# A change to a kernel

A Trainium2 kernel in raw Bass. Each change is traced through the code before it is run; then its result is given, and at the end why.

## The inputs

From the reference program:

~~~python
D_MODEL = 1024
BATCH = 1
SEQ = 256
DEPTH = 2
PLE_DIM = 256
ROPE_THETA = 10000.0
EPS = 1e-6
NEG_INF = -1e30
HEAD_DIM = 64
A_HEADS = 8
A_KV_GROUPS = 2
A_CMP_LEN = 32
A_CMP_STRIDE = 16
A_CMP_HIDDEN = 256
A_SEL_LEN = 64
A_TOPK = 16
A_WINDOW = 512
A_Q_CHUNK = 128
A_FORCE_BONUS = 1e4
B_HEADS = 8
B_KV_HEADS = 2
B_WINDOW = 128
B_BLOCK = 128
C_HEADS = 8
C_Q_RANK = 256
C_KV_RANK = 256
C_NOPE = 64
C_ROPE = 32
C_V = 64
C_Q_BLOCK = 128
D_FF = int(math.ceil(8 * D_MODEL / 3 / 256)) * 256
A_Q = A_HEADS * HEAD_DIM
A_KV = A_KV_GROUPS * HEAD_DIM
A_GATES = A_HEADS * 3
B_Q = B_HEADS * HEAD_DIM
B_KV = B_KV_HEADS * HEAD_DIM
IN_SIZES = (A_Q, A_KV, A_KV, A_KV, A_KV, A_KV, A_KV, A_GATES, B_Q, B_KV, B_KV, C_Q_RANK, C_KV_RANK, C_ROPE)
IN_COLS = sum(IN_SIZES)
A_OUT = A_HEADS * HEAD_DIM
B_OUT = B_HEADS * HEAD_DIM
C_OUT = C_HEADS * C_V
MEM_LEN = 256
CONV_WIDTH = 4
SSD_D_INNER = D_MODEL
SSD_HEAD_DIM = 64
SSD_HEADS = SSD_D_INNER // SSD_HEAD_DIM
SSD_GROUPS = 2
def setup_inputs(seed=0):
    out = dict(first_inputs(seed))
    for name, value in second_inputs(seed + 1).items():
        if name != "x":
            out[name + "_2"] = value
    return out
def setup_inputs(seed=0):
    import zlib
    import numpy as np
    out = dict(_drawn_inputs(seed))
    spreads = {}
    factors = {'a_cmp_pos_k': 5.27,
     'b_sinks': 5.005,
     'c_q_norm': 5.286,
     'c_kv_norm': 3.265,
     'ple_norm': 3.438,
     'norm_xattn_2': 8.0,
     'norm_mem_2': 8.0,
     'norm_ffn_2': 7.651,
     'norm_final_2': 8.698,
     'ssd_conv_b_2': 3.256,
     'ssd_norm_2': 4.419,
     'ml_conv_b_2': 4.407,
     'ml_i_bias_2': 64.0,
     'ml_norm_2': 7.428,
     'hgrn_lb_logits_2': 8.0,
     'hgrn_norm_2': 6.205}
    for name, (base, spread) in spreads.items():
        noise = np.random.default_rng([zlib.crc32(name.encode()), seed]).standard_normal(out[name].shape)
        drawn = base * np.exp(spread * noise) if base else spread * noise
        out[name] = __import__('jax').numpy.asarray(drawn.astype(out[name].dtype))
    for name, factor in factors.items():
        out[name] = (out[name] * factor).astype(out[name].dtype)
    return out
~~~

## The kernel

This version passes the check below. Parts that the changes do not touch are left out, as marked.

~~~python
from contextlib import ExitStack, contextmanager
import numpy as np
import concourse.bass as bass
from concourse import mybir
F32 = mybir.dt.float32
F32R = mybir.dt.float32r
I32 = mybir.dt.int32
U32 = mybir.dt.uint32
ALU = mybir.AluOpType
ACT = mybir.ActivationFunctionType
AX = mybir.AxisListType.X
P = 128
D = 1024
KT = D // P
T = 256
# ... lines 16 to 19 left out
HD = 64
BLK = 512
CHUNK_BLOCKS = 4
CHUNK = BLK * CHUNK_BLOCKS
ARENA = 28600
SLOTS = 8
BATCHES = 20
N_CMP = (T - 32) // 16 + 1
# ... lines 28 to 43 left out
    at, out = 0, {}
# ... lines 45 to 74 left out
        self.eng, self.sem, self.n = eng, sem, 0
# ... lines 76 to 83 left out
class Linear:
    def __init__(self, k, n, chunk0, group0):
        self.k, self.n, self.chunk0, self.group0 = k, n, chunk0, group0
    def chunk_ends(self, block):
        return block % CHUNK_BLOCKS == CHUNK_BLOCKS - 1 or block == self.k * self.n - 1
class Split:
    HIGH_SLOTS = 3
    def __init__(self, k, ph, start, without=0, quarters=False, ready={}):
        self.k, self.ph, self.quarters = k, ph, quarters
        self.first, self.last = ph.first_chunk + len(ready), k.next_chunk - without
# ... lines 94 to 98 left out
    def chunk_high(self, act, v):
        k, c = self.k, v - self.first
        k.wait_chunk(act, v)
        if c >= self.HIGH_SLOTS and v not in self.home:
            old = v - self.HIGH_SLOTS
            act.wait_ge(k.ring_free[old % SLOTS], k.uses_before(old) + 1)
        act.activation(self.high_of(v), k.ring[:, v % SLOTS, :], ACT.Copy).then_inc(self.ph.sem("chunk_high"), 1)
    def chunk_low(self, dve, v):
        k, c = self.k, v - self.first
        dve.wait_ge(self.ph.sem("chunk_high"), c + 1)
        whole = k.ring[:, v % SLOTS, :]
# ... lines 110 to 119 left out
    def quarter(self, i):
        return slice(i * BLK, (i + 1) * BLK)
    def quarters_high(self, act, quarters):
        for i in quarters:
            if i == 0:
                self.k.wait_chunk(act, self.first)
            whole = self.k.ring[:, self.first % SLOTS, :]
# ... lines 127 to 129 left out
    def quarters_low(self, dve, quarters):
        for i in quarters:
# ... lines 132 to 136 left out
            dve.tensor_tensor(self.k.ring_low[slot][:, cols], self.k.ring[:, slot, cols], self.high[:, 0, cols].bitcast(F32), ALU.subtract
# ... lines 138 to 153 left out
    def upto(self, part, lin, n, ahead):
        end = min(lin.chunk0 + -(-(n + 1) * lin.k // CHUNK_BLOCKS) + ahead, self.last)
        begin, self.done[part] = self.done[part], max(end, self.done[part])
        return range(begin, end)
    def parts(self, v, block):
        cols = slice(block % CHUNK_BLOCKS * BLK, (block % CHUNK_BLOCKS + 1) * BLK)
# ... lines 160 to 176 left out
    def sem(self, what):
        if what not in self.sems:
            self.sems[what] = self.kern.nc.alloc_semaphore(name=f"{self.name}_{what}_{self.kern.n_phases}")
        return self.sems[what]
# ... lines 181 to 198 left out
class Kernel:
    def __init__(self, nc, dram, stack):
# ... lines 201 to 205 left out
        def sb(name, shape, dt=F32):
            return stack.enter_context(nc.sbuf_tensor(name, shape, dt))
# ... lines 208 to 210 left out
        self.ring, ring_offset = sb_placed("ring", [P, SLOTS, CHUNK])
# ... lines 212 to 215 left out
        self.ident = sb("ident", [P, P])
# ... lines 217 to 234 left out
        self.ring_free = [stack.enter_context(nc.semaphore(f"ring_free{s}")) for s in range(SLOTS)]
# ... lines 236 to 288 left out
    def load_ahead(self, sp, ph, first=None, end=None):
        end = self.next_chunk if end is None else end
        for v in range(ph.first_chunk if first is None else first, end):
# ... lines 292 to 304 left out
            sp.wait_ge(self.ring_free[s], uses)
            sp.dma_start(self.ring[:, s, :], self.dram["stream"][source]
                         ).then_inc(self.ring_full[s], 16)
        if self.layer is not None and end == CHUNKS_1:
            for a in range(max(CHUNKS_1 + SLOTS, VIRTUAL_1), VIRTUAL_1 + SLOTS):
                s = a % SLOTS
                sp.wait_ge(self.ring_free[s], (self.layer + 1) * USES_1[s])
                sp.dma_start(self.ring[:, s, :], self.dram["stream"][(self.layer + 1) * CHUNKS_1 + (a - VIRTUAL_1)]
                             ).then_inc(self.ring_full[s], 16)
    def linear_tok(self, pe, ph, lin, xT, widths=None, split=None, turned=None, between={}):
        for n in range(lin.n):
            self.linear_group(pe, ph, lin, xT, False, widths, split, n, turned, between)
    def linear_T(self, pe, ph, lin, xT, split=None, turned=None, between={}):
        for n in range(lin.n):
            self.linear_group(pe, ph, lin, xT, True, None, split, n, turned, between)
    def linear_group(self, pe, ph, lin, xT, feature_major, widths, split, n, turned=None, between={}):
# ... lines 321 to 324 left out
        for k in range(lin.k):
# ... lines 326 to 330 left out
            v = lin.chunk0 + block // CHUNK_BLOCKS
# ... lines 332 to 335 left out
            else:
                if block % CHUNK_BLOCKS == 0:
                    self.wait_chunk(pe, v)
                passes = [(xT, self.ring[:, v % SLOTS, (block % CHUNK_BLOCKS) * BLK:(block % CHUNK_BLOCKS + 1) * BLK])]
            if feature_major:
                for f in range(4):
                    for i, (x, w) in enumerate(passes):
                        last = pe.matmul(self.ps[:, 2 * pair + f // 2, (f % 2) * T:(f % 2 + 1) * T],
                                         w[:, f * P:(f + 1) * P], x[:, k, :], start=(k == 0 and i == 0 and f % 2 == 0),
                                         stop=(k == lin.k - 1 and i == len(passes) - 1 and f % 2 == 1),
                                         skip_group_check=True)
# ... lines 347 to 352 left out
            if lin.chunk_ends(block) and k < lin.k - 1:
                last.then_inc(self.ring_free[v % SLOTS], 1)
        last.then_inc(ph.sem("pair_done"), 1)
    def linear_piece(self, pe, ph, lin, x, n, ks, fs, turned, done, toks=slice(0, T), frees=None, first=None, after=0):
# ... lines 357 to 362 left out
        for k in ks:
# ... lines 364 to 366 left out
            v = lin.chunk0 + block // CHUNK_BLOCKS
            self.wait_chunk(pe, v)
            w = self.ring[:, v % SLOTS, block % CHUNK_BLOCKS * BLK:(block % CHUNK_BLOCKS + 1) * BLK]
            for f in fs:
                last = pe.matmul(self.ps[:, 2 * pair + f // 2, (f % 2) * T + toks.start:(f % 2) * T + toks.stop], w[:, f * P:(f + 1) * P],
                                 x[:, k, toks], start=(k == 0 and f % 2 == 0), stop=(k == lin.k - 1 and f % 2 == 1), skip_group_check=True)
            if frees and lin.chunk_ends(block) and k < lin.k - 1:
                last.then_inc(self.ring_free[v % SLOTS], 1)
        if ks[-1] == lin.k - 1 and done:
            last.then_inc(ph.sem(done), 1)
    def take(self, eng, ph, lin, n, release=True):
# ... lines 378 to 380 left out
        if release and lin.chunk_ends(block):
            eng.sem_inc(self.ring_free[(lin.chunk0 + block // CHUNK_BLOCKS) % SLOTS], 1)
        pair = g % 2
        return self.ps[:, 2 * pair:2 * pair + 2, :], ph.sem(f"pair_free{pair}")
    def keep_busy(self, pe, bank, count):
        for _ in range(count):
            pe.matmul(self.ps[:, bank, 0:2 * P], self.ident[:], self.causal[:], start=True, stop=True)
    def transposes(self, pe, ph, name, groups, banks):
        for i, group in enumerate(groups):
            if i >= len(banks):
                pe.wait_ge(ph.sem(f"{name}_copied"), i - len(banks) + 1)
            for src, col in group:
                p, f = src.shape[0], int(np.prod(src.shape[1:]))
                last = pe.transpose(self.ps[0:f, banks[i % len(banks)], col:col + p], src, self.ident[0:p, 0:p])
# ... lines 395 to 400 left out
    def rstd_vector_before(self, dve, ph, link, ss, ms, width, tag=""):
        ins = dve.tensor_scalar(ms, ss, 1.0 / width, EPS, ALU.mult, ALU.add)
        ins.then_inc(ph.sem("mean_ready" + tag), 1)
    def rstd_scalar(self, act, ph, link, ms, y, tag="", turn=1):
        act.wait_ge(ph.sem("mean_ready" + tag), turn)
        act.activation(y, ms, ACT.Sqrt).then_inc(ph.sem("rough_ready" + tag), 1)
    def rstd_vector_after(self, dve, ph, link, ms, y, t, tag="", turn=1):
# ... lines 408 to 413 left out
class Turned:
    def __init__(self, ph, sources, parts, diag=None, tag="mix_"):
# ... lines 416 to 421 left out
    def turn(self, pe):
# ... lines 423 to 426 left out
        for j in range(self.groups):
            if j >= 4:
                pe.wait_ge(self.split_ready, 2 * (j - 4) + 2)
            for i in (2 * j, 2 * j + 1):
                tile, f = self.sources[i // KT][0], i % KT
                for m in range(MT):
                    out, x = self.bank(i)[:, m * P:(m + 1) * P], tile[:, m, f * P:(f + 1) * P]
                    if self.diag is None:
                        last = pe.transpose(out, x, self.kern.ident[:])
# ... lines 436 to 449 left out
class Norm(Turned):
    def __init__(self, ph, x, gain, parts, diag, junk=None, tag="norm_", stat=0):
        super().__init__(ph, [(x, gain)], parts, diag[:, 0:MT * P].rearrange("p (m t) -> p m t", m=MT), tag)
        self.ph, self.x, self.tag = ph, x, tag
# ... lines 454 to 460 left out
    def statistics(self, dve, link):
# ... lines 462 to 465 left out
        for m in range(MT):
            dve.tensor_scalar(self.diag[:, m, :], self.kern.ident[:], self.y[:, m:m + 1], None, ALU.mult).then_inc(self.diag_ready, 1)
class LateNorm:
    HALF = KT // 2
    def __init__(self, ph, x, gain, parts, junk, tag, stat=0):
        self.ph, self.kern, self.x, self.gain, self.high, self.low, self.junk, self.tag = ph, ph.kern, x, gain, parts[0], parts[1], junk, tag
# ... lines 472 to 478 left out
    def turn(self, pe, half):
        pe.wait_ge(self.x_added, half + 1)
        for i in self.tiles(half):
            for m in range(MT):
                last = pe.transpose(self.bank(i)[:, m * P:(m + 1) * P], self.x[:, m, i * P:(i + 1) * P], self.kern.ident[:])
# ... lines 484 to 508 left out
class TileNorm:
    HALF = KT // 2
    def __init__(self, ph, x, gain, whole, junk, tag, stat):
        self.ph, self.kern, self.x, self.gain, self.whole, self.junk, self.tag = ph, ph.kern, x, gain, whole, junk, tag
# ... lines 513 to 517 left out
        at = (i % 2) * T + m * P
# ... lines 519 to 521 left out
    def turn(self, pe, m, half):
        pe.wait_ge(self.x_added, 2 * m + half + 1)
        for i in self.tiles(half):
            last = pe.transpose(self.bank(i, m), self.x[:, m, i * P:(i + 1) * P], self.kern.ident[:])
# ... lines 526 to 531 left out
    def half_squares(self, act, half):
        act.wait_ge(self.x_added, half + 1)
        cols = slice(half * BLK, (half + 1) * BLK)
# ... lines 535 to 552 left out
    def finish(self, dve, link, m):
        one = slice(m, m + 1)
# ... lines 555 to 575 left out
def constants_phase(k):
    with k.phase("constants") as ph:
# ... lines 578 to 587 left out
        with k.engines(ph) as block:
            @block.sync
            def _(sp):
# ... lines 591 to 594 left out
                for s in range(SLOTS):
                    sp.dma_start(k.ring[:, s, :], k.dram["stream"][s]).then_inc(k.ring_full[s], 16)
# ... lines 597 to 599 left out
            def _(pool):
                link = Chain(pool, ph.sem("pool_chain"))
                for tile, value in ((k.ident, 0.0), (k.ones, 1.0), (k.causal, 0.0), (k.band, 0.0),
# ... lines 603 to 610 left out
                select(k.ident[:], ALU.not_equal, 1.0, 0, [[-1, P]], 1)
# ... lines 612 to 660 left out
class Tiles1:
    def __init__(self, k):
# ... lines 663 to 687 left out
        self.win, _ = k.at(ARENA - 32 * 4 * N_CMP, 32, 4 * N_CMP)
# ... lines 689 to 696 left out
        self.hid, self.hid2 = self.kvcT[:, 0, :], self.kvcT[:, 1, :]
# ... lines 698 to 702 left out
        self.hidT, b = k.in_hT(b, 2, 4, N_CMP)
# ... lines 704 to 712 left out
def project_phase(k, z):
    with k.phase("project") as ph:
# ... lines 715 to 723 left out
        n4 = 4 * N_CMP
# ... lines 725 to 727 left out
        with k.engines(ph) as block:
            @block.sync
            def _(sp):
                k.load_ahead(sp, ph, end=gates.chunk0)
                if k.layer == 0:
                    sp.dma_start(k.gain_row[:], k.dram["gain_rows"][0]).then_inc(ph.sem("gain_loaded"), 16)
                k.load_ahead(sp, ph, gates.chunk0)
# ... lines 735 to 737 left out
            def _(pe):
# ... lines 739 to 752 left out
                def turn_heads(first, count):
                    def turn(pe):
                        pe.wait_ge(ph.sem("rotated"), 3)
                        for i in range(first, first + count):
                            if i >= 2:
                                pe.wait_ge(ph.sem("heads_copied"), i - 1)
                            for src, col in jobs[i]:
                                last = pe.transpose(k.ps[:, 6 + i % 2, col:col + P], src, k.ident[:])
# ... lines 761 to 770 left out
            def _(pool):
                pool.memset(z.win[0:HD, :, 2 * N_CMP:n4], 0.0).then_inc(ph.sem("windows_padded"), 1)
                pool.memset(z.win[HD:P, :, 0:2 * N_CMP], 0.0).then_inc(ph.sem("windows_padded"), 1)
            @block.vector
            def _(dve):
# ... lines 776 to 818 left out
                for g in range(2):
                    steps = z.kvcT[:, g, :].rearrange("p (n s) -> p s n", s=16)
                    for a in range(2):
                        for kv in range(2):
                            rows, at = slice(HD * kv, HD * kv + HD), (2 * kv + g) * N_CMP
                            dve.tensor_tensor(z.win[rows, 16 * a:16 * a + 16, at:at + N_CMP], steps[rows, :, a:a + N_CMP],
                                              bc(pos[rows, 16 * a:16 * a + 16].unsqueeze(2), [HD, 16, N_CMP]), ALU.add)
# ... lines 826 to 858 left out
    def __init__(self, q, key, value, n_keys, scale, out, mask, coef=None, sink=None, add=False):
        self.q, self.key, self.value, self.n_keys, self.scale, self.out = q, key, value, n_keys, scale, out
        self.mask, self.coef, self.sink, self.add = mask, coef, sink, add
        self.key_tiles = [(i, min(P, n_keys - i)) for i in range(0, n_keys, P)]
    def per_group(self, ap):
        return ap.rearrange("p (g h) -> p g h", g=2)
BOUND = 1.0e38
def mixed_attention_phase(k, z, batches):
    nb = len(batches)
    probs, probsT, sums, nmax = z.probs, z.probsT, z.sum, z.nmax
    with k.phase("attention") as ph:
        w1, qup, kvup = ph.linear("cmp_w1", grouped=False), ph.linear("q_up"), ph.linear("kv_up")
# ... lines 871 to 877 stand in the diff
        branch_low_at = k.ring_low[branch % SLOTS]
        halves = [slice(CHUNK // 2, CHUNK), slice(0, CHUNK // 2)]
        def scores_ps(b):
            return k.ps[:, 2 * (b % 2):2 * (b % 2) + 2, :].rearrange("p a (h n) -> p (a h) n", h=2)
        def out_ps(b):
            return k.ps[:, 6, 0:T]
        def up_bank(i):
            return shared if i < 5 else spare
        def turn_bank(i):
            return shared if i in (4, 6) else spare
        def turn_of(i):
            return (z.qC, z.qcT, z.kC, z.kcT)[i % 4 // 2 * 2:][:2] + ((0, 2, 0, 2, 1, 3, 1, 3)[i],)
        with k.engines(ph) as block:
            @block.sync
            def _(sp):
                k.load_ahead(sp, ph)
# ... lines 894 to 899 stand in the diff
                pool.wait_ge(ph.sem("up_copied"), 3)
                x1, x2 = z.qC[:, :, :, HD:HD + 16], z.qC[:, :, :, HD + 16:96]
                shape = [P, MT, 8, 16]
                c, s = bc(cos.unsqueeze(2), shape), bc(sin.unsqueeze(2), shape)
                link.note(pool.tensor_tensor(z.t3, x1, s, ALU.mult))
                link(pool.tensor_tensor(z.t4, x2, s, ALU.mult))
                link.note(pool.tensor_tensor(x1, x1, c, ALU.mult))
                link(pool.tensor_tensor(x2, x2, c, ALU.mult))
                link.note(pool.tensor_tensor(x1, x1, z.t4, ALU.subtract))
                link(pool.tensor_tensor(x2, x2, z.t3, ALU.add))
                pool.sem_inc(ph.sem("queries_rotated"), 1)
                pool.wait_ge(ph.sem("hidden_done"), 1)
                pool.tensor_copy(z.kC[:, :, :, HD:96], bc(z.kpr.unsqueeze(2), [P, MT, 8, 32])).then_inc(ph.sem("keys_roped"), 1)
            @block.tensor
            def _(pe):
# ... lines 915 to 927 left out
                def turn(b):
# ... lines 929 to 934 left out
                    for i, (k0, n) in enumerate(bt.key_tiles):
                        for h in range(4):
                            last = pe.transpose(k.ps[0:n, 4 + i, h * P:(h + 1) * P], probs[:, b % 3, h, k0:k0 + n], k.ident[:])
# ... lines 938 to 941 left out
                    if b >= 1:
                        pe.wait_ge(ph.sem("out_copied"), b)
                    for pair in ((0, 2), (1, 3)):
                        for i in range(len(bt.key_tiles)):
                            for h in pair:
                                v, n = bt.value(h, i), bt.key_tiles[i][1]
                                base, at = HD * (h // 2), h % 2
                                last = pe.matmul(out_ps(b)[base:base + HD, at * P:(at + 1) * P], v, probsT[0:n, b % 2, i, h, :],
                                                 start=(i == 0), stop=(i == len(bt.key_tiles) - 1))
                    last.then_inc(ph.sem("out_ready"), 1)
                def hidden(first, count):
                    for step in range(first, first + count):
# ... lines 954 to 961 stand in the diff
                        last.then_inc(ph.sem("hidden_done"), 1)
                def query_up(i):
                    if i == 0:
                        k.wait_chunk(pe, qup.chunk0)
                    if i >= 1:
                        pe.wait_ge(ph.sem("up_copied"), i)
                    w = k.ring[:, qup.chunk0 % SLOTS, :]
                    if i < 2:
                        for j in range(2):
                            last = pe.matmul(up_bank(i), z.cT[:, j, i * P:(i + 1) * P], w[:, j * BLK:(j + 1) * BLK], start=(j == 0), stop=(j == 1))
                    else:
                        for m in range(MT):
                            for j in range(2):
                                last = pe.matmul(up_bank(i)[:, m * T:(m + 1) * T], z.cT[:, j, m * P:(m + 1) * P],
                                                 w[:, (2 + j) * BLK:(2 + j) * BLK + T], start=(j == 0), stop=(j == 1))
                    last.then_inc(ph.sem("up_done"), 1)
                def key_up(i):
                    n, m = divmod(i - 3, 2)
                    if i == 3:
                        k.wait_chunk(pe, kvup.chunk0)
# ... lines 982 to 988 stand in the diff
                    for j in range(2):
                        last = pe.matmul(up_bank(i), z.cT[:, 2 + j, m * P:(m + 1) * P], w[:, (2 * n + j) * BLK:(2 * n + j + 1) * BLK],
# ... lines 991 to 1004 stand in the diff
                    for g in range(2):
                        for j in range(2):
                            last = pe.matmul(spare[0:N_CMP, P + g * HD:P + (g + 1) * HD], z.hidT[:, j, 2 + g, :], w2v[:, j, :],
                                             start=(j == 0), stop=(j == 1))
                    last.then_inc(ph.sem("compressed_done"), 1)
                def turn_heads(i):
                    if i == 0:
                        pe.wait_ge(ph.sem("queries_rotated"), 1)
                        pe.wait_ge(ph.sem("up_copied"), 7)
                        pe.wait_ge(ph.sem("keys_roped"), 1)
                    elif i < 4:
                        pe.wait_ge(ph.sem("c_copied"), i)
# ... lines 1017 to 1019 left out
                    for a in range(2):
                        for m in range(MT):
                            last = pe.transpose(turn_bank(i)[0:96, a * T + m * P:a * T + (m + 1) * P], src[:, m, 2 * j + a, :], k.ident[:])
                    last.then_inc(ph.sem("c_turned"), 1)
                scores(0)
                scores(1)
                hidden(0, 8)
                for b in range(nb):
                    if b + 2 < nb:
                        scores(b + 2)
                    if 1 <= b <= 3:
                        query_up(b - 1)
                    if 4 <= b <= 5:
                        key_up(b - 1)
                    if 12 <= b <= 13:
                        turn_heads(2 * b - 21)
                    turn(b)
                    if b >= 1:
# ... lines 1038 to 1048 stand in the diff
                    if 9 <= b <= 11:
                        turn_heads(b - 9)
                    if 12 <= b <= 13:
                        turn_heads(2 * b - 20)
                    if b == 14:
                        turn_heads(7)
                values(nb - 1)
            @block.vector
            def _(dve):
                link = Chain(dve, ph.sem("dve_chain"))
                def mask(b):
                    bt = batches[b]
                    dve.wait_ge(ph.sem("scores_ready"), b + 1)
# ... lines 1062 to 1094 left out
                    if bt.coef is not None:
                        link(dve.tensor_tensor(bt.per_group(s), bt.per_group(s), bt.coef, ALU.mult))
                    p = probs[:, b % 3, :, 0:bt.n_keys]
                    dve.tensor_tensor(p, p, bc(s.unsqueeze(2), [P, 4, bt.n_keys]), ALU.mult).then_inc(ph.sem("probs_scaled"), 1)
                def out(b):
                    bt = batches[b]
                    dve.wait_ge(ph.sem("out_ready"), b + 1)
                    o = out_ps(b).rearrange("p (h n) -> p h n", h=2)
                    if bt.add:
                        dve.wait_ge(ph.sem("out_copied"), b)
                        ins = dve.tensor_tensor(bt.out, o, bt.out, ALU.add)
                    else:
                        ins = dve.tensor_copy(bt.out, o)
# ... lines 1108 to 1116 stand in the diff
                def hidden_gelu():
                    dve.wait_ge(ph.sem("hidden_exp"), 1)
# ... lines 1119 to 1127 stand in the diff
                    dve.tensor_copy(z.vcmp[0:N_CMP], spare[0:N_CMP, P:2 * P].rearrange("p (a b) -> p a b", a=2)
                                    ).then_inc(ph.sem("compressed_copied"), 1)
                def take_heads(i):
                    dve.wait_ge(ph.sem("c_turned"), i + 1)
                    _, dst, j = turn_of(i)
                    dve.tensor_copy(dst[0:96, 2 * j:2 * j + 2, :].rearrange("p a t -> p (a t)"), turn_bank(i)[0:96, :]
                                    ).then_inc(ph.sem("c_copied"), 1)
                def heads_low(i, turn):
                    dve.wait_ge(ph.sem("heads_high"), turn)
                    dve.tensor_tensor(z.oT_low[:, i], z.oT[:, i], z.heads_high[:, i].bitcast(F32), ALU.subtract
                                      ).then_inc(ph.sem("heads_split"), 1)
                def branch_low(i):
                    dve.wait_ge(ph.sem("branch_high"), i + 1)
# ... lines 1141 to 1146 stand in the diff
                    scale(b)
                    if b >= 2:
                        out(b - 2)
                    if 17 <= b <= 18:
                        branch_low(b - 17)
                    if b == 19:
                        heads_low(1, 1)
                    if b + 2 < nb:
                        mask(b + 2)
                    if b == 3:
                        take_hidden()
                    if b == 4:
# ... lines 1159 to 1166 stand in the diff
                        take_heads(2 * b - 21)
                        take_heads(2 * b - 20)
                    if b == 14:
                        take_heads(7)
                out(nb - 2)
                heads_low(0, 2)
                out(nb - 1)
            @block.scalar
            def _(act):
                link = Chain(act, ph.sem("act_chain"))
                def exps(b):
                    bt = batches[b]
# ... lines 1179 to 1195 left out
                def take_query(i):
# ... lines 1197 to 1199 left out
                    else:
                        act.sem_inc(k.ring_free[qup.chunk0 % SLOTS], 1)
                        act.activation(flat_qC[:, :, BLK:768], up_bank(i).rearrange("p (m d) -> p m d", m=MT), ACT.Copy
                                       ).then_inc(ph.sem("up_copied"), 1)
                def take_key(i):
# ... lines 1205 to 1208 left out
                    if i == 6:
                        act.sem_inc(k.ring_free[kvup.chunk0 % SLOTS], 1)
# ... lines 1211 to 1222 left out
                def branch_high(i):
                    if i == 0:
                        k.wait_chunk(act, branch)
                    act.activation(z.branch_high[:, halves[i]], k.ring[:, branch % SLOTS, halves[i]], ACT.Copy
# ... lines 1227 to 1229 left out
                for b in range(nb):
# ... lines 1231 to 1236 left out
                    if b == 5:
                        act.wait_ge(ph.sem("cubes_ready"), 1)
                        act.activation(hid2, hid2, ACT.Exp, scale=-1.5957691216057308).then_inc(ph.sem("hidden_exp"), 1)
# ... lines 1240 to 1256 left out
def back_phase(k, z):
    with k.phase("back") as ph:
# ... lines 1259 to 1282 left out
        with k.engines(ph) as block:
            @block.sync
            def _(sp):
                k.load_ahead(sp, ph, end=ffn_in.chunk0)
# ... lines 1287 to 1290 left out
                k.load_ahead(sp, ph, ffn_in.chunk0, gate.chunk0)
# ... lines 1292 to 1294 left out
                k.load_ahead(sp, ph, gate.chunk0)
# ... lines 1296 to 1324 left out
            def _(act):
                def merged_high(n):
                    act.wait_ge(ph.sem("merged_ready"), n + 1)
                    cols = slice(half * n, half * n + half)
                    act.activation(z.merged_high[:, cols, :], z.mergedT[:, cols, :], ACT.Copy).then_inc(ph.sem("merged_high"), 1)
                def round_hidden(n):
                    act.wait_ge(ph.sem("hidden_ready"), n + 1)
# ... lines 1332 to 1372 left out
            def _(dve):
                link = Chain(dve, ph.sem("dve_chain"))
                def merged_low(n):
                    dve.wait_ge(ph.sem("merged_high"), n + 1)
                    cols = slice(half * n, half * n + half)
# ... lines 1378 to 1418 left out
                for m in range(MT):
                    dve.tensor_scalar(diag[:, m, :], k.ident[:], norm.y[:, m:m + 1], None, ALU.mult).then_inc(ph.sem("diag_ready"), 1)
# ... lines 1421 to 1423 left out
                for n in range(ffn_in.n):
# ... lines 1425 to 1436 left out
                    dve.tensor_tensor(up, up, silu[:, n % 2], ALU.mult).then_inc(ph.sem("hidden_ready"), 1)
# ... lines 1438 to 1457 left out
def first_layer(k):
# ... lines 1459 to 1463 left out
    group = lambda h: slice(HD * (h // 2), HD * (h // 2) + HD)
    def batch(kind, pair, m):
        toks = slice(m * P, (m + 1) * P)
# ... lines 1467 to 1471 left out
        both = lambda ap: ap.rearrange("p (g h) -> p g h", g=2)[:, :, 2 * pair:2 * pair + 2]
# ... lines 1473 to 1522 left out
def even_mixer_phase(k, z):
    with k.phase("even_mixer") as ph:
# ... lines 1525 to 1544 left out
        with k.engines(ph) as block:
# ... lines 1546 to 1549 left out
            def _(pe):
                def rows(s):
# ... lines 1552 to 1567 left out
                def turn_x(i):
                    def turn(pe):
                        if i >= 2:
                            pe.wait_ge(ph.sem("x_copied"), i - 1)
                        for src, col in jobs[i]:
                            last = pe.transpose(k.ps[:, 6 + i % 2, col:col + P], src, k.ident[:])
# ... lines 1574 to 1589 left out
                rows(0)
                k.linear_group(pe, ph, lx, parts, True, None, split, 2)
                rows(1)
# ... lines 1593 to 1608 left out
                rows(2)
                k.linear_group(pe, ph, lz, parts, False, None, split, 0)
                own(1)
                rows(3)
# ... lines 1613 to 1714 left out
            def _(dve):
# ... lines 1716 to 1726 left out
                def mask(s):
# ... lines 1728 to 1731 left out
                    rows = flat(6).rearrange("p (h l) -> p h l", l=P)
                    dve.tensor_tensor(z.decay[:, g], rows, bc(k.upper_add[:].unsqueeze(1), [P, 8, P]), ALU.add
# ... lines 1734 to 1817 left out
def mlstm_phase(k, z):
    with k.phase("mlstm") as ph:
        H, DH = 4, 256
# ... lines 1821 to 1832 left out
        it, logf, bcum, r, mt, at_, emt, rb = (st(i).rearrange("p (m h) -> p m h", m=MT) for i in range(8))
# ... lines 1834 to 1837 left out
        w = lambda lin: k.ring[:, lin.chunk0 % SLOTS, :].rearrange("p (h a e) -> p h a e", h=H, a=2)
        xc = z.xcT[:, XBC_T:20, :]
        with k.engines(ph) as block:
# ... lines 1841 to 1891 left out
            def _(dve):
# ... lines 1893 to 1907 left out
                rows = [k.ps[:, 4 + c, :].rearrange("p (h s) -> p h s", h=H) for c in range(MT)]
                link(dve.tensor_reduce(rmax[:, 0:H], rows[0], AX, ALU.max))
# ... lines 1910 to 1914 left out
                for c in range(MT):
                    link(dve.tensor_tensor(g[:, H * c:H * c + H, :], rows[c], bc(k.causal[:, P:2 * P].unsqueeze(1), [P, H, P]), ALU.add))
# ... lines 1917 to 1969 left out
                for i in range(2 * H):
                    c, h = divmod(i, H)
                    cols = slice(h * DH, (h + 1) * DH)
# ... lines 1973 to 1976 left out
            def _(pe):
                for i in range(4):
                    lin = lq if i < 2 else lk
                    if i % 2 == 0:
                        k.wait_chunk(pe, lin.chunk0)
# ... lines 1982 to 1994 left out
                pe.sem_inc(k.ring_free[lq.chunk0 % SLOTS], 1)
                k.wait_chunk(pe, lv.chunk0)
# ... lines 1997 to 2003 left out
                for c in range(MT):
                    for h in range(H):
                        last = pe.matmul(k.ps[:, 4 + c, h * P:(h + 1) * P], bc(r[:, c, h:h + 1], [P, P]), k.ident[:], start=True, stop=True)
                last.then_inc(ph.sem("rows_done"), 1)
                pe.wait_ge(ph.sem("v_copied"), 2)
                pe.sem_inc(k.ring_free[lv.chunk0 % SLOTS], 1)
# ... lines 2010 to 2014 left out
                def scores(i):
                    c, h = divmod(i, H)
                    toks = slice(c * P, (c + 1) * P)
# ... lines 2018 to 2046 left out
                for i in range(2 * H):
                    pe.wait_ge(ph.sem("mixed"), i + 1)
                    pe.transpose(k.ps[:, 4 + i % 2, 0:P], qk[:, i % 2], k.ident[:]).then_inc(ph.sem("qk_turned"), 1)
# ... lines 2050 to 2053 left out
                    if i == 0:
                        pe.wait_ge(ph.sem("kw_ready"), 1)
                        pe.sem_inc(k.ring_free[lk.chunk0 % SLOTS], 1)
# ... lines 2057 to 2069 left out
def mixer_out(k, ph, split, lin, sources, gains, memory, mem_norm):
# ... lines 2071 to 2073 left out
    def sync(sp):
        sp.dma_start(memory, k.dram["mem"]).then_inc(ph.sem("mem_loaded"), 16)
        k.load_ahead(sp, ph, end=lin.chunk0 + chunks_of(lin.k, lin.n))
    def tensor(pe):
        mix.turn(pe)
        k.linear_tok(pe, ph, lin, (mix_high, mix_low), split=split, turned=mix, between={(1, 2): mem_norm.turn})
# ... lines 2080 to 2125 left out
def odd_mixer_phase(k, z):
    with k.phase("odd_mixer") as ph:
# ... lines 2128 to 2145 left out
        with k.engines(ph) as block:
# ... lines 2147 to 2150 left out
            def _(pe):
                def att(m):
                    toks = slice(m * P, (m + 1) * P)
# ... lines 2154 to 2177 left out
                for c in range(3):
                    rows, m = slice(HD * (c % 2), HD * (c % 2) + HD), c // 2
                    if c > 0:
                        pe.wait_ge(ph.sem("gate_ready"), c)
                    for h in range(8):
                        last = pe.matmul(flat(LOCAL[c])[:, h * P:(h + 1) * P], z.kd[rows, m, h, :], z.v[rows, m, h * P:(h + 1) * P],
# ... lines 2184 to 2186 left out
                for c in range(1, 4):
                    pe.wait_ge(ph.sem("state_ready"), c)
                    out = slice(HD * (c % 2), HD * (c % 2) + HD)
# ... lines 2190 to 2273 left out
            def _(dve):
# ... lines 2275 to 2293 left out
                def carry(c):
                    dve.wait_ge(ph.sem("carried_done"), c)
                    rows = slice(HD * (c % 2), HD * (c % 2) + HD)
                    o = z.y[rows, c // 2, :]
                    link(dve.tensor_tensor(o, flat(CARRIED[c - 1])[rows, :], o, ALU.add))
# ... lines 2299 to 2369 left out
def cross_attention(k, ph, split, lins, expert_lin, memory, mem_norm, mem_parts, late_start, expert_loads, expert_early):
# ... lines 2371 to 2379 left out
    spare, _ = k.at(a, 2, D)
# ... lines 2381 to 2387 left out
    split.home[lo.chunk0 + 3], _ = k.at_parts(SCORES_FROM + 16 * PE_KEYS, CHUNK)
# ... lines 2389 to 2391 left out
    norm = Norm(ph, k.x, k.p2("norm_xattn"), (x_high, k.hT_low), diag, junk=(spare[:, 0, :], spare[:, 1, :]), tag="x_", stat=8)
    def sync(sp):
        k.load_ahead(sp, ph, lk.chunk0, lo.chunk0)
        expert_loads(sp)
        k.load_ahead(sp, ph, lo.chunk0, expert_lin.chunk0)
    def tensor(pe):
# ... lines 2398 to 2403 left out
        def turn(m):
            pe.wait_ge(ph.sem("probs_scaled"), m + 1)
            for i in range(2):
                for h in range(4):
                    last = pe.transpose(k.ps[:, bank(m) + i, h * P:(h + 1) * P], probs[:, m, h, i * P:(i + 1) * P], k.ident[:])
# ... lines 2409 to 2420 left out
        def outputs(m):
            pe.wait_ge(ph.sem("out_split"), m + 1)
            toks = slice(m * P, (m + 1) * P)
            for n in range(2):
# ... lines 2425 to 2427 left out
                for kt in range(KT):
# ... lines 2429 to 2431 left out
                    chunk = lo.chunk0 + block_at // CHUNK_BLOCKS
# ... lines 2433 to 2437 left out
                    if m == 1 and lo.chunk_ends(block_at) and kt < KT - 1:
                        last.then_inc(k.ring_free[chunk % SLOTS], 1)
                last.then_inc(ph.sem("first_tile_out" if m == 0 else "pair_done"), 1)
        k.linear_T(pe, ph, lk, (mem_high, mem_low), split, turned=mem_norm, between={(1, 0): norm.turn})
# ... lines 2442 to 2445 left out
        k.linear_T(pe, ph, lq, (x_high, k.hT_low), split, turned=norm)
        k.linear_group(pe, ph, lv, (mem_high, mem_low), False, None, split, 0, between={(0, 1): both_scores})
# ... lines 2448 to 2455 left out
        link = Chain(act, ph.sem("xa_act_chain"))
# ... lines 2457 to 2495 left out
    def vector(dve, link):
# ... lines 2497 to 2515 left out
        for m in range(MT):
            dve.wait_ge(ph.sem("out_high"), m + 1)
            toks = slice(m * P, (m + 1) * P)
# ... lines 2519 to 2522 left out
class Peer:
    def __init__(self, k):
# ... lines 2525 to 2547 left out
        self.rows, a = k.at(a, 4, 2 * D)
# ... lines 2549 to 2552 left out
        for values, to, at in jobs:
            link.note(dve.max(to[:, 0:8], values))
        link.sync()
        for values, to, at in jobs:
            link.note(dve.max_index(at[:, 0:8], to[:, 0:8], values))
        link.sync()
    def top16(self, dve, link, jobs, have=0):
        if have == 0:
            self.top8(dve, link, jobs)
        for values, to, at in jobs:
            link.note(dve.match_replace(values, to[:, 0:8], values, -3e38))
        link.sync()
        for values, to, at in jobs:
            link.note(dve.max(to[:, 8:16], values))
        link.sync()
        for values, to, at in jobs:
# ... lines 2569 to 2573 left out
    def keys(self, dve, link, u, which, have=0):
        self.top16(dve, link, self.key_jobs(u, which), have)
    def first_eight(self, dve, ph, link, staged):
        E = PE_TOP // 2
        own = slice(PE_TOP, PE_TOP + E)
# ... lines 2579 to 2585 left out
        at = self.raw2[:, 1, 0:E]
# ... lines 2587 to 2600 left out
        link(dve.scalar_tensor_tensor(out=self.index[:, 0:E], in0=self.part[:, 0, own], scalar=float(PE_KEYS),
                                      in1=self.part[:, 1, own], op0=ALU.mult, op1=ALU.add))
# ... lines 2603 to 2630 left out
    def place(self, dve, ph, link, u, n, staged):
        had = PE_TOP // 2 if u == 0 else 0
        slots = slice(UNIT_FROM[u] + had, UNIT_FROM[u + 1])
        link(dve.scalar_tensor_tensor(out=self.index[:, slots], in0=self.part[:, 0, had:n * PE_TOP], scalar=float(PE_KEYS),
                                      in1=self.part[:, 1, had:n * PE_TOP], op0=ALU.mult, op1=ALU.add))
        dve.tensor_copy(staged[:, slots], self.index[:, slots]).then_inc(ph.sem("routed"), 1)
    def share(self, dve, ph, link, u, n):
        slots = slice(UNIT_FROM[u], UNIT_FROM[u + 1])
# ... lines 2639 to 2682 left out
def experts(k, ph, lq, lo, z, norm, layer):
# ... lines 2684 to 2687 left out
    first = lq.chunk0
# ... lines 2689 to 2691 left out
    rows = [z.rows[:, r, :] for r in range(4)] + [k.ring[:, slot[c], :] for c in range(8)]
    late, _ = k.at(z.late_start, 4, 2 * D)
    rows += [late[:, r, :] for r in range(4)]
# ... lines 2695 to 2700 left out
    def sync(sp):
# ... lines 2702 to 2713 left out
        for c in range(8):
# ... lines 2715 to 2721 left out
            sp.wait_ge(k.ring_free[slot[c]], k.uses_before(a))
            sp.dma_start(k.ring[:, slot[c], :], k.dram["stream"][DEPTH * CHUNKS_1 + a]
# ... lines 2724 to 2729 left out
    def pool(pool):
# ... lines 2731 to 2734 left out
        for g in range(GROUPS):
# ... lines 2736 to 2747 left out
            elif 2 <= pair < 6:
                for c in (2 * pair - 4, 2 * pair - 3):
                    pool.wait_ge(k.ring_free[slot[c]], k.uses_before(first + c) + 1)
# ... lines 2751 to 2753 left out
            for s in range(g * PER_GROUP, (g + 1) * PER_GROUP):
                pool.indirect_dma_start(rows[row_of[s]], None, table, bass.IndirectOffsetOnAxis(ap=staged[:, s:s + 1], axis=0)
                                        ).then_inc(k.gathered[row_of[s]], 16)
    def vector(dve, link):
# ... lines 2758 to 2780 left out
        z.keys(dve, link, 0, (0, 1), have=8)
# ... lines 2782 to 2793 left out
        def dot(g, which=0):
            for s in range(g * PER_GROUP, (g + 1) * PER_GROUP) if which == 0 else [g * PER_GROUP + which - 1]:
                row, r = row_of[s], s % ROWS
                dve.wait_ge(k.gathered[row], 16 * (layer * row_of.count(row) + use_of[s] + 1))
                dve.tensor_tensor_reduce(rows[row][:, 0:D], rows[row][:, 0:D], z.xt[:, s // SLOTS_PER_TOKEN, :], 1.0, 0.0,
                                         ALU.mult, ALU.add, dots[:, r:r + 1]).then_inc(ph.sem("dots_done"), 1)
        def weigh(g):
# ... lines 2801 to 2810 left out
            for s in mine:
# ... lines 2812 to 2815 left out
                dve.scalar_tensor_tensor(out=x, in0=rows[row_of[s]][:, D:2 * D], scalar=z.weights[:, s % ROWS:s % ROWS + 1], in1=x,
# ... lines 2817 to 2859 left out
    def scalar(act):
        link = Chain(act, ph.sem("act_chain"))
# ... lines 2862 to 2898 left out
        def diagonals(g):
# ... lines 2900 to 2902 left out
            for s in range(g * PER_GROUP, (g + 1) * PER_GROUP):
# ... lines 2904 to 2906 left out
                act.activation(diag[:, r, :], k.ident[:], ACT.Copy, scale=z.weights[:, r:r + 1]).then_inc(ph.sem("diag_ready"), 1)
# ... lines 2908 to 2957 left out
    first_tile, second_tile = slice(0, P), slice(P, T)
# ... lines 2959 to 2967 left out
        k.linear_piece(pe, ph, lq, k.hT, 0, range(0, 4), range(0, 2), norm, None, toks=first_tile, first=False)
# ... lines 2969 to 2975 left out
    def tensor(pe):
# ... lines 2977 to 2987 left out
        def add_rows(g):
# ... lines 2989 to 2991 left out
            for s in range(g * PER_GROUP, (g + 1) * PER_GROUP):
                if s % 4 == 3:
                    continue
                for n in range(2):
                    last = pe.matmul(k.ps[:, bank + n, :], diag[:, s % ROWS, :], rows[row_of[s]][:, D + n * BLK:D + (n + 1) * BLK],
# ... lines 2997 to 3017 left out
def attend_phase(k, layer, name, sources, gains):
    z = Peer(k)
    with k.phase(name) as ph:
# ... lines 3021 to 3024 left out
        at = 2 * KT * T
        memory, at = k.at(at, MT, D)
        spare, _ = k.at(at, 2, 2 * D)
        mem_high, at = k.at_parts(at, KT, T)
        mem_low, at = k.at_parts(at, KT, T)
        mem_diag, _ = k.at(NORM_ROWS + MT * P, MT * P)
        mem_norm = Norm(ph, memory, k.p2("norm_mem"), (mem_high, mem_low), mem_diag,
                        junk=(spare[:, 0, 0:D], spare[:, 1, 0:D]), tag="mem_", stat=32)
# ... lines 3033 to 3102 left out
def layer_chunks(i, a):
# ... lines 3104 to 3108 left out
    both = np.stack([gate.reshape(D, FF_T // 2, 256), up.reshape(D, FF_T // 2, 256)], axis=2).reshape(D, -1)
    w1 = np.concatenate([a["a_cmp_w1_k"][i].reshape(32, HD, 256).transpose(1, 0, 2),
                         a["a_cmp_w1_v"][i].reshape(32, HD, 256).transpose(1, 0, 2)])
    w1 = w1.reshape(P, 4, CHUNK).transpose(1, 0, 2)
    pair_rows = lambda w: paired(w.T).T
    parts = [chunked(paired(cut["q"])), chunked(cat("ks", "kw", "bk", "kc")), chunked(paired(cut["bq"])),
             chunked(cat("vc", "vs", "vw", "bv")), chunked(cat("cq", "ckv")), chunked(a["w_branch_gate"][i]), w1,
# ... lines 3116 to 3120 left out
    two = lambda w: rows_of(w).reshape(P, -1)
# ... lines 3122 to 3179 left out
~~~

## The check

Each version is built for the chip and then run in the instruction-level simulator with its race detector on. The run must end, and the outputs must be finite and agree with the reference within bounds. A version can fail by a data race, a semaphore race, a deadlock, NaN or inf, wrong values, a read of memory that it has not written, or a refusal by the build. The simulator fills memory that was never written with NaN and refuses most reads of bytes that still belong to an earlier tile.

## Change 1, to the kernel above

~~~diff
--- before.py
+++ after.py
@@ -871,7 +871,9 @@
         cos, sin = k.rope[:, 0, :, 32:48], k.rope[:, 1, :, 32:48]
         w2k, w2v = k.p1("w2k", 2), k.p1("w2v", 2)
         n4 = 4 * N_CMP
-        hid, hid2 = z.hid[0:n4], z.hid2[0:n4]
+        hid, hid2 = z.hidT.rearrange("p j a n -> p (j a n)"), z.hid2[:, 0:2 * n4]
+        step_rows = [slice(0, n4), slice(HD, HD + n4)]
+        both_steps = z.hid2[:, P:P + n4]
         flat_qC = z.qC.rearrange("p m h d -> p m (h d)")
         spare, shared = k.ps[:, 7, :], k.ps[:, 5, :]
         branch = k.next_chunk
@@ -894,6 +896,8 @@
             @block.gpsimd
             def _(pool):
                 link = Chain(pool, ph.sem("pool_chain"))
+                pool.memset(z.hid[HD // 2:HD], 0.0).then_inc(ph.sem("hidden_padded"), 1)
+                pool.wait_ge(ph.sem("hidden_padded"), 1)
                 kpe = z.small[:, :, 0:32].unsqueeze(2)
                 rotate(pool, link, kpe, z.kpr.unsqueeze(2), cos, sin, z.t3[:, :, 0:1], z.t4[:, :, 0:1]).then_inc(ph.sem("kpe_rotated"), 1)
                 pool.wait_ge(ph.sem("kpe_rotated"), 1)
@@ -954,8 +958,8 @@
                         v = w1.chunk0 + step // 8
                         if step % 8 == 0:
                             k.wait_chunk(pe, v)
-                        last = pe.matmul(spare[0:n4, 0:T], z.win[:, step, :], k.ring[:, v % SLOTS, (step % 8) * T:(step % 8 + 1) * T],
-                                         start=(step == 0), stop=(step == 31))
+                        last = pe.matmul(spare[step_rows[step % 2], 0:T], z.win[:, step, :], k.ring[:, v % SLOTS, (step % 8) * T:(step % 8 + 1) * T],
+                                         start=(step < 2), stop=(step >= 30))
                         if step % 8 == 7 and step < 31:
                             last.then_inc(k.ring_free[v % SLOTS], 1)
                     if step == 31:
@@ -982,7 +986,7 @@
                     if i < 5:
                         pe.wait_ge(ph.sem("up_copied"), i)
                     if i == 5:
-                        pe.wait_ge(ph.sem("hidden_copied"), 1)
+                        pe.wait_ge(ph.sem("hidden_taken"), 1)
                     if i == 6:
                         pe.wait_ge(ph.sem("compressed_copied"), 1)
                     w = k.ring[:, kvup.chunk0 % SLOTS, :]
@@ -991,14 +995,15 @@
                                          start=(j == 0), stop=(j == 1))
                     last.then_inc(ph.sem("up_done"), 1)
                 def turn_hidden():
+                    pe.wait_ge(ph.sem("hidden_copied"), 2)
+                    pe.sem_inc(k.ring_free[(w1.chunk0 + 3) % SLOTS], 1)
+                    for j in range(2):
+                        last = pe.matmul(spare[:, j * n4:(j + 1) * n4], z.hid[0:HD + n4, j * P:(j + 1) * P], both_steps[0:HD + n4],
+                                         start=(j == 0), stop=(j == 1), skip_group_check=True)
+                    last.then_inc(ph.sem("hidden_turned"), 1)
+                def compress():
                     pe.wait_ge(ph.sem("up_copied"), 6)
                     pe.wait_ge(ph.sem("hidden_gelu"), 1)
-                    pe.sem_inc(k.ring_free[(w1.chunk0 + 3) % SLOTS], 1)
-                    for j in range(2):
-                        last = pe.transpose(spare[:, j * n4:(j + 1) * n4], hid[:, j * P:(j + 1) * P], k.ident[0:n4, 0:n4])
-                    last.then_inc(ph.sem("hidden_turned"), 1)
-                def compress():
-                    pe.wait_ge(ph.sem("hidden_ready"), 1)
                     for g in range(2):
                         for j in range(2):
                             pe.matmul(spare[HD * g:HD * g + HD, 0:N_CMP], w2k[:, j, :], z.hidT[:, j, g, :], start=(j == 0), stop=(j == 1))
@@ -1038,11 +1043,11 @@
                         values(b - 1)
                     if b <= 3:
                         hidden(8 + 6 * b, 6)
+                    if b == 4:
+                        turn_hidden()
                     if b == 5:
                         key_up(5)
                     if b == 6:
-                        turn_hidden()
-                    if b == 7:
                         compress()
                     if b == 8:
                         key_up(6)
@@ -1108,9 +1113,13 @@
                     ins.then_inc(ph.sem("out_copied"), 1)
                 def take_hidden():
                     dve.wait_ge(ph.sem("hidden_done"), 1)
-                    dve.tensor_copy(hid, spare[0:n4, 0:T]).then_inc(ph.sem("hidden_copied"), 1)
+                    dve.wait_ge(ph.sem("hidden_padded"), 1)
+                    for rows in step_rows:
+                        dve.tensor_copy(z.hid[rows], spare[rows, 0:T]).then_inc(ph.sem("hidden_copied"), 1)
                 def hidden_cubes():
-                    dve.wait_ge(ph.sem("hidden_copied"), 1)
+                    dve.wait_ge(ph.sem("hidden_turned"), 1)
+                    dve.tensor_copy(hid, spare[:, 0:2 * n4]).then_inc(ph.sem("hidden_taken"), 1)
+                    dve.wait_ge(ph.sem("hidden_taken"), 1)
                     link(dve.tensor_tensor(hid2, hid, hid, ALU.mult))
                     link(dve.tensor_scalar(hid2, hid2, 0.044715, 1.0, ALU.mult, ALU.add))
                     dve.tensor_tensor(hid2, hid2, hid, ALU.mult).then_inc(ph.sem("cubes_ready"), 1)
@@ -1119,9 +1128,6 @@
                     link(dve.tensor_scalar(hid2, hid2, BOUND, 1.0, ALU.min, ALU.add))
                     link(dve.reciprocal(hid2, hid2))
                     dve.tensor_tensor(hid, hid, hid2, ALU.mult).then_inc(ph.sem("hidden_gelu"), 1)
-                def hidden_across():
-                    dve.wait_ge(ph.sem("hidden_turned"), 1)
-                    dve.tensor_copy(z.hidT.rearrange("p j a n -> p (j a n)"), spare[:, 0:2 * n4]).then_inc(ph.sem("hidden_ready"), 1)
                 def take_compressed():
                     dve.wait_ge(ph.sem("compressed_done"), 1)
                     link(dve.tensor_copy(z.kcmpT, spare[:, 0:N_CMP]))
@@ -1141,6 +1147,7 @@
                     cols = halves[i]
                     dve.tensor_tensor(branch_low_at[:, cols], k.ring[:, branch % SLOTS, cols], z.branch_high[:, cols].bitcast(F32),
                                       ALU.subtract).then_inc(ph.sem("branch_split"), 1)
+                link(dve.tensor_tensor(both_steps, k.ident[:, 0:n4], k.ident[:, HD:HD + n4], ALU.add))
                 mask(0)
                 mask(1)
                 for b in range(nb):
@@ -1159,8 +1166,6 @@
                         hidden_cubes()
                     if b == 5:
                         hidden_gelu()
-                    if b == 6:
-                        hidden_across()
                     if b == 7:
                         take_compressed()
                     if 12 <= b <= 13:
~~~

### Trace

**Step 1. The diff, hunk by hunk.**
- Hunk 1: `hid` becomes the flat view of `z.hidT`, [128, 120]. `hid2` becomes `z.hid2[:, 0:120]`. With N_CMP = 15 and n4 = 60, the new `step_rows` is [0:60, 64:124] and the new `both_steps` is `z.hid2[:, 128:188]`.
- Hunk 2: Pool zeroes `z.hid[32:64]`, increments `hidden_padded` and waits on it.
- Hunk 3: the `hidden` matmuls alternate between partitions 0:60 and 64:124 of `spare` (bank 7), with `start=(step < 2)` and `stop=(step >= 30)`.
- Hunk 4: `key_up(5)` waits on `hidden_taken` instead of `hidden_copied`.
- Hunk 5: `turn_hidden` becomes two matmuls against `both_steps`, waiting on `hidden_copied` ≥ 2. The waits on `up_copied` 6 and `hidden_gelu` move to `compress`.
- Hunk 6: `turn_hidden` moves to b = 4 and `compress` to b = 6.
- Hunk 7: `take_hidden` makes two copies. `hidden_cubes` first copies `spare[:, 0:120]` into `hid`.
- Hunks 8 and 10: `hidden_across` and `hidden_ready` are removed.
- Hunk 9: VectorE builds `both_steps` from `k.ident` before `mask(0)`.

**Step 2. Accumulation in `hidden`.** The calls are `hidden(0, 8)`, then (8,6), (14,6), (20,6), (26,6), which cover steps 0 to 31. Do the two `start` flags clear each other's bits?
- The Trainium skill, "PSUM — Partial Sum Buffer", states that a first matmul clears the bits of the bank only on the quadrants it writes, and that groups in different quadrants are independent.
- Step 0 writes partitions 0–59, quadrants 0–1. Step 1 writes 64–123, quadrants 2–3. Step 2 adds onto step 0.
- Steps 30 and 31 each close one group.
- The page warns that inactive partitions 60–63 and 124–127 get their bit set over stale data. Nothing reads them, since `take_hidden` copies only `spare[rows, 0:T]`.
- Output start 64 is a legal column position. The printed `values` matmuls also write at `base = HD * (h // 2)`.
- `hidden_done` sits on step 31, and matmuls complete in program order, so it covers step 30.

The groups stay separate.

**Step 3. Who writes `z.hid[0:124]` before `turn_hidden` reads it?**
- Rows 0–59 and 64–123 come from the two copies. Rows 60–63 come from the memset of 32:64.
- Rows 32–59 are written twice. `dve.wait_ge(ph.sem("hidden_padded"), 1)` orders the copy after the memset.
- TensorE waits on `hidden_copied` ≥ 2, which follows that wait, so the zeros are ordered too.
- The memset covers 32 partitions from 32, one quadrant of SBUF, which Pool can reach.
- `z.hid` is `kvcT[:, 0, :]`, last read in `project_phase`. The phase boundary lines are left out.

All 124 rows are defined.

**Step 4. The value of `both_steps`.** `both_steps[p, c] = ident[p, c] + ident[p, 64 + c]` for c < 60, so it is 1 at p = c and at p = 64 + c. Rows 60–63 are zero.
- The matmul gives `out[f, c] = hid[c, f] + hid[64 + c, f]`, the transposed sum of even and odd steps, of shape [128, 60].
- K = 124 on both operands, both starting at partition 0.
- Both `ident` inputs start at partition 0, so there is no quadrant mismatch.
- Columns 128:188 are disjoint from `hid2`, columns 0:120, and lie inside the 256 columns.

The arithmetic matches the old transpose.

**Step 5. Is `both_steps` ordered before its read?** It is written through `link(...)`. In the printed code, `link` stands between dependent VectorE instructions as their wait; the body of `Chain` is left out. The `take_hidden` copies follow on the same engine at b = 3, and TensorE reads only after `hidden_copied` ≥ 2. The write is therefore complete long before that read.

**Step 6. Flags in `turn_hidden`.**
- j = 0 starts, writes all 128 partitions at columns 0:60, and clears bank 7's bits on all four quadrants.
- j = 1 has no start and writes columns 60:120. Does it add onto the old hidden sums there? Its bits were just cleared, so it overwrites. This is the first of the two working idioms on the page cited in step 2: one start and disjoint columns.
- `skip_group_check=True` is set.

No stale addend enters.

**Step 7. Bank 7, access by access.**
- `hidden` writes, then `hidden_done`, then two VectorE reads (`hidden_copied` 1, 2).
- `turn_hidden` writes after count 2, then `hidden_turned`, then the VectorE copy, then `hidden_taken`.
- `key_up(5)` uses `up_bank(5)`, which is `spare`, and waits on `hidden_taken`. ScalarE's `take_key(5)` should raise `up_copied` to 6; the lines are left out.
- `compress` waits on `up_copied` ≥ 6, then `compressed_done`, then `take_compressed`.
- `key_up(6)` waits on `compressed_copied`.

Each handover has its own wait.

**Step 8. Waits that went with the removed block.** `hidden_ready` guarded `z.hidT` for `compress`. Now `hidden_gelu` is incremented by `tensor_tensor(hid, hid, hid2, ALU.mult)`, the last writer of `z.hidT`, and `compress` waits on it.
- The same-engine read after the new copy is closed by `dve.wait_ge(ph.sem("hidden_taken"), 1)`.
- `hidden_copied` had one increment and now has two, both from VectorE, with a single waiter at 2. `hidden_padded`, `hidden_taken` and `hidden_turned` are each incremented once.
- `z.hidT` is now written at b = 4 instead of b = 6. It is allocated at `k.in_hT(b, 2, 4, N_CMP)`; its neighbours and its dtype are left out.

**Step 9. The ring release.** `pe.sem_inc(k.ring_free[(w1.chunk0 + 3) % SLOTS], 1)` is a sequencer instruction and is not itself a completion signal. It follows the wait on `hidden_copied` ≥ 2, which follows `hidden_done` on step 31, the last reader of that chunk. The count per slot is unchanged, so the refill cannot overtake the read.

**Step 10. Is there a cycle?**
- VectorE at b = 3 waits on `hidden_done`, which TensorE gives at the end of its b = 3.
- TensorE at b = 4 runs `scores(6)`, `key_up(3)`, `turn(4)`, `values(3)`, then `turn_hidden`. `turn(4)` needs `scale(4)`, which VectorE issues before `hidden_cubes` in b = 4. `values(3)` needs `out_copied` ≥ 3, from `out(2)` in VectorE's b = 4, also before it.
- VectorE's `mask(6)` needs `scores(6)`, issued first in TensorE's b = 4. The inner waits of `scores` are left out, and with three `probs` slots and two score banks they concern earlier batches.
- `turn_hidden` needs only VectorE's b = 3, so `hidden_turned` arrives and `hidden_cubes` proceeds.
- TensorE's b = 5 `key_up(5)` then passes. ScalarE's b = 5 gets `cubes_ready`. VectorE's b = 5 gives `hidden_gelu`.
- `compress` at b = 6 needs the same two counts that `turn_hidden` needed at b = 6 before. `take_compressed` at b = 7 now finds `compressed_done` earlier.

Every wait is met by work issued ahead of it.

**Step 11. Values.** GELU is elementwise, so applying it after the transpose changes nothing. Every element of [128, 120] is written by the copy, and the result of `exp` is clamped to `BOUND` before the reciprocal. Only the summation order differs.

**Step 12. Forecast.** No fault follows from the printed lines. The riskiest new access is the read of `z.hid[0:HD + n4]` across the padded rows 60–63. It is closed by the memset, `hidden_padded` and `pe.wait_ge(ph.sem("hidden_copied"), 2)`. The residual risk lies in the unseen placement of `z.hidT` and in the group check on the alternating `hidden` groups. The version is expected to pass.

Verdict before the run: it passes the check (chance of passing: 82 in 100).

### Result

The version passed the check. It also gave the right result on a Trainium2 chip.

## Why change 1 passed

A near version failed with a data race:

~~~text
RaceCondition: Serialization hazard (Pool instruction with Q7 core 0 writing SBUF partitions 32-47 then Pool instruction with Q7 core 2 writing SBUF partitions 32-47): the earlier instruction is Pool instruction #28 and engine Pool is only synchronized with Pool instructions through #27 when the current instruction issues; two Q7 cores both reading, or both writing, the same 16 SBUF partitions at the same time can corrupt data and hang the Pool engine (seen on trn2 hardware). Make the Pool engine wait for the earlier instruction's completion before it issues the current one.
Earlier instruction:
[cut]
~~~

From that version to this one:

~~~diff
--- before.py
+++ after.py
@@ -898,4 +898,5 @@
                 link = Chain(pool, ph.sem("pool_chain"))
                 pool.memset(z.hid[HD // 2:HD], 0.0).then_inc(ph.sem("hidden_padded"), 1)
+                pool.wait_ge(ph.sem("hidden_padded"), 1)
                 kpe = z.small[:, :, 0:32].unsqueeze(2)
                 rotate(pool, link, kpe, z.kpr.unsqueeze(2), cos, sin, z.t3[:, :, 0:1], z.t4[:, :, 0:1]).then_inc(ph.sem("kpe_rotated"), 1)
~~~

One place where the change could break was on Pool. The change adds `pool.memset(z.hid[HD // 2:HD], 0.0)`, a write to partitions 32–63, directly ahead of `rotate(pool, link, kpe, ...)`. The near version lacks only `pool.wait_ge(ph.sem("hidden_padded"), 1)` between the two, and it failed with a serialization hazard.

The deciding rule comes from the message: two Q7 cores both writing the same 16 SBUF partitions at once can corrupt data and hang Pool, so Pool must wait for the earlier instruction's completion. The message names core 0, then core 2, on partitions 32–47. Instruction #28 is likely the memset, with core 0 serving its first 16 partitions, and the later one is likely the first write in `rotate`, whose body is left out. The two need not share bytes, only partitions.

The Trainium skill, "GPSIMD Engine Reference", agrees that consecutive Pool instructions do not hold the cores apart.

The wait holds `rotate` until the memset completes. This version passed the check and was right on the chip; no chip run of the near version is shown.

The trace in hindsight. One detail is wrong, without effect on the forecast: step 10 speaks of two score banks, but `scores_ps` takes two banks per batch, so there are two pairs of banks. Steps 2, 3, 6 and 7 carried the forecast: separate quadrants for the two `hidden` groups, zeroed rows 60–63, one start in `turn_hidden`, a wait at each handover of bank 7. The trace listed the Pool wait in step 1 but never tested it: step 3 checked the memset against VectorE and TensorE, not against `rotate`, its neighbour on Pool, where the near version failed. Steps 3, 5, 7, 8 and 10 rested on left-out lines: the phase boundary, `Chain`, `take_key`, the placement of `z.hidT`, the waits inside `scores`, `turn` and `values`. The result settles step 12's doubts: the run accepted the alternating groups, and the values were right.

To carry over. When a change adds a Pool instruction that starts above partition 0, such as a memset of partitions 32–63, check that a wait or an explicit drain orders Pool after its completion before the next Pool instruction that writes those partitions with other Q7 cores, even of another tensor.
